# A change to a kernel

A Trainium2 kernel in raw Bass. Each change is traced through the code before it is run; then its result is given, and at the end why.

## The inputs

From the reference program:

~~~python
D_MODEL = 1024
BATCH = 1
SEQ = 2048
DEPTH = 1
DEC_BATCH = 8
DEC_SEQ = 4
PAST_LEN = 16384
PAGE_SIZE = 128
N_META = 16
D_MIX = D_MODEL
D_POOL = D_MIX // 2
D_REC = D_MIX - D_POOL
POOL_WINDOWS = (2, 4, 8, 16)
N_POOL_GROUPS = len(POOL_WINDOWS)
POOL_GROUP = D_POOL // N_POOL_GROUPS
POOL_BUF = max(POOL_WINDOWS) - 1
REC_HEAD_F = 128
N_REC_HEADS = D_REC // REC_HEAD_F
REC_HEAD_I = D_REC // N_REC_HEADS
REC_CHUNK = 64
D_FF = 2816
CONV_W = 3
D_IN = D_POOL + 4 * D_REC
EPS = 1e-6
kernel_name = 'hymba_pool_hgrn2_convffn_step'
_drawn_inputs = setup_inputs
def setup_inputs(seed: int = 0) -> dict:
    key = jax.random.key(seed)
    ks = jax.random.split(key, 21)
    nrm = lambda k, shape, s: jax.random.normal(k, shape, jnp.float32) * s
    return {
        'x_prompt': nrm(ks[0], (BATCH, SEQ, D_MODEL), 1.0),
        'x_sample': nrm(ks[1], (DEC_BATCH, DEC_SEQ, D_MODEL), 1.0),
        'state_pool': nrm(ks[2], (DEPTH, DEC_BATCH, POOL_BUF, D_POOL), 1.0),
        'state_rec': nrm(ks[3], (DEPTH, DEC_BATCH, N_REC_HEADS, REC_HEAD_F, REC_HEAD_I), 0.3),
        'state_conv': nrm(ks[4], (DEPTH, DEC_BATCH, CONV_W - 1, D_FF), 1.0),
        'meta_tokens': nrm(ks[5], (N_META, D_MODEL), 1.0),
        'norm1_g': 1.0 + nrm(ks[6], (DEPTH, D_MODEL), 0.02),
        'w_in': nrm(ks[7], (DEPTH, D_MODEL, D_IN), D_MODEL ** -0.5),
        'w_pool': nrm(ks[8], (DEPTH, N_POOL_GROUPS, POOL_GROUP, POOL_GROUP), POOL_GROUP ** -0.5),
        'pool_scale': 1.0 + nrm(ks[9], (DEPTH, D_POOL), 0.02),
        'lb_raw': nrm(ks[10], (DEPTH, D_REC), 0.1),
        'rec_norm_g': 1.0 + nrm(ks[11], (DEPTH, REC_HEAD_I), 0.02),
        'w_out': nrm(ks[12], (DEPTH, D_MIX, D_MODEL), D_MIX ** -0.5),
        'norm2_g': 1.0 + nrm(ks[13], (DEPTH, D_MODEL), 0.02),
        'w_a': nrm(ks[14], (DEPTH, D_MODEL, D_FF), D_MODEL ** -0.5),
        'w_b': nrm(ks[15], (DEPTH, D_MODEL, D_FF), D_MODEL ** -0.5),
        'conv_w': nrm(ks[16], (DEPTH, CONV_W, D_FF), CONV_W ** -0.5),
        'conv_b': nrm(ks[17], (DEPTH, D_FF), 0.01),
        'w_down': nrm(ks[18], (DEPTH, D_FF, D_MODEL), D_FF ** -0.5),
        'final_g': 1.0 + nrm(ks[19], (D_MODEL,), 0.02),
    }
def setup_inputs(seed=0):
    import zlib
    import numpy as np
    out = dict(_drawn_inputs(seed))
    spreads = {}
    factors = {'meta_tokens': 4.452,
     'pool_scale': 5.268,
     'rec_norm_g': 6.982,
     'norm2_g': 2.751,
     'conv_b': 8.0,
     'final_g': 2.843}
    for name, (base, spread) in spreads.items():
        noise = np.random.default_rng([zlib.crc32(name.encode()), seed]).standard_normal(out[name].shape)
        drawn = base * np.exp(spread * noise) if base else spread * noise
        out[name] = __import__('jax').numpy.asarray(drawn.astype(out[name].dtype))
    for name, factor in factors.items():
        out[name] = (out[name] * factor).astype(out[name].dtype)
    return out
~~~

## The kernel

This version passes the check below. Parts that the changes do not touch are left out, as marked.

~~~python
from contextlib import ExitStack, contextmanager
import numpy as np
import concourse.bass as bass
from concourse import mybir
F32 = mybir.dt.float32
F32R = mybir.dt.float32r
ALU = mybir.AluOpType
ACT = mybir.ActivationFunctionType
P = 128
D_MODEL = 1024
SEQ = 2048
DEC_BATCH = 8
# ... lines 13 to 16 left out
HEADS = 4
# ... lines 18 to 22 left out
HEAD = N_META + SAMPLES
SEQS = 1 + DEC_BATCH
BLOCK = 512
BLOCKS = SEQ // BLOCK
TILES = BLOCK // P
WIDE = HEAD + BLOCK
KD = D_MODEL // P
# ... lines 30 to 44 stand in the diff
C_RESET = C_MASK + (1 + LEVELS) * P
C_HMASK = C_RESET + WIDE
C_SEQ = C_HMASK + (1 + HEAD_LEVELS) * HEAD
# ... lines 48 to 54 stand in the diff
    s, q = np.arange(P)[:, None], np.arange(P)[None, :]
# ... lines 56 to 79 left out
class Order:
    def __init__(self, engine, sem):
        self.engine, self.sem, self.base, self.n = engine, sem, 0, 0
# ... lines 83 to 88 left out
    def loop(self, lo, hi, marks):
        base, n = self.base, self.n
        with self.engine.Fori(lo, hi) as i:
            self.base, self.n = base + n + (i - lo) * marks, 0
            yield i
# ... lines 94 to 100 stand in the diff
            return ctx.enter_context(nc.sbuf_tensor(name, shape, dt))
        def sem(name):
            return ctx.enter_context(nc.semaphore(name))
        h_hi = sb("h_hi", [P, KD, WIDE], F32R)
        h_lo = sb("h_lo", [P, KD, WIDE], F32R)
        x_tok = sb("x_tok", [P, TILES + 1, D_MODEL])
        with nc.sbuf_tensor("w_raw", [P, 4, 2, UNIT], F32) as w_raw:
# ... lines 108 to 112 left out
        with nc.sbuf_tensor("pooled", [P, HEADS, WIDE], F32) as pooled:
            pass
        with nc.sbuf_tensor("h_pair", [P, KD, 2 * HEAD], F32R) as h_pair:
            pass
        act_hi = sb("act_hi", [P, 2, WIDE], F32R)
        act_lo = sb("act_lo", [P, 2, WIDE], F32R)
# ... lines 119 to 125 stand in the diff
        norms = sb("norms", [P, 4, TILES + 1])
        sumsq, var, rstd, rtmp = (norms[:, i, :] for i in range(4))
        osumsq = sb("osumsq", [P, TILES + 1, HEADS])
        ovar = sb("ovar", [P, (TILES + 1) * HEADS])
        orstd = sb("orstd", [P, (TILES + 1) * HEADS])
# ... lines 131 to 133 left out
        o_junk = sb("o_junk", [P, P])
        g_end = sb("g_end", [P, HEADS, TILES])
        arena = sb("arena", [P, 24956])
        ps = ctx.enter_context(nc.psum_tensor("ps", [P, 8, 512], F32))
        ident = tab[:, C_IDENT:C_IDENT + P]
# ... lines 139 to 143 left out
        def part(at, *shape):
            n = int(np.prod(shape))
            v = arena[:, at:at + n]
            if len(shape) == 2:
                return v.rearrange("p (a b) -> p a b", a=shape[0])
            if len(shape) == 3:
                return v.rearrange("p (a b c) -> p a b c", a=shape[0], b=shape[1])
            return v
# ... lines 152 to 155 left out
        fg = part(19488, D_MODEL)
# ... lines 157 to 163 stand in the diff
        f_r = part(14080, 2, WIDE)
        f_one = part(19008, 2, WIDE)
# ... lines 166 to 171 stand in the diff
        kd_tok = part(21598, 2, P)
# ... lines 173 to 201 left out
        w_hi_ready, w_ready, unit_done = sem("w_hi_ready"), sem("w_ready"), sem("unit_done")
        tab_loaded, vec_loaded, small_loaded = sem("tab_loaded"), sem("vec_loaded"), sem("small_loaded")
# ... lines 204 to 211 left out
        xn_ready, hxn_ready, xt_done, hxt_done = sem("xn_ready"), sem("hxn_ready"), sem("xt_done"), sem("hxt_done")
        t32_ready, ht32_ready, h_hi_ready, hh_hi_ready = (
# ... lines 214 to 220 stand in the diff
            sem("pool_in_t"), sem("pool_in_taken"), sem("u_rows_t"), sem("u_rows_ready"))
        dec_ready, dec_exp, kd_ready, eg_ready, qe_ready, lv_ready = (
            sem("dec_ready"), sem("dec_exp"), sem("kd_ready"), sem("eg_ready"), sem("qe_ready"), sem("lv_ready"))
# ... lines 224 to 235 stand in the diff
            sem("ovar_ready"), sem("oguess_ready"), sem("y_ready"), sem("yt_done"), sem("y_hi"), sem("y_taken"))
# ... lines 237 to 255 left out
        def win(w):
            return slice(w * P, (w + 1) * P)
        def main(t):
            return slice(HEAD + P * t, HEAD + P * (t + 1))
# ... lines 260 to 283 left out
        def _(sp):
# ... lines 285 to 289 left out
            def unit(b, slot, u, fours, dst, src):
                if not (isinstance(b, int) and isinstance(u, int) and u < 4):
                    sp.wait_ge(unit_done, b * UNITS + u - 3)
                    if isinstance(b, int):
                        sp.wait_ge(split_stored[slot], 16 * fours)
                    elif isinstance(u, int) and u < 4:
                        sp.wait_ge(split_stored[slot], 16 * (UNITS // 4))
                if not isinstance(b, int):
                    sp.dma_start(w_both[:, slot].rearrange("p a n -> p (a n)").bitcast(F32), split(u)).then_inc(w_loaded[slot], 16)
                    return
                sp.dma_start(dst, src).then_inc(w_loaded[slot], 16)
                if not isinstance(u, int) or u >= 3:
                    keep((slot + 1) % 4, u - 3)
            def raw(slot, k):
                return w_raw[:, slot, 0, :].rearrange("p (k n) -> p k n", k=k)
            w_in_t = w_in.rearrange("(k p) n -> p k n", p=P)
# ... lines 306 to 309 left out
            def body(b):
                for s in range(4):
                    unit(b, s, U_F + s, U_F // 4, raw(s, KD), w_in_t[:, :, 1024 + s * P:1024 + (s + 1) * P])
                for s in range(4):
                    unit(b, s, U_Q + s, U_Q // 4, raw(s, KD), w_in_t[:, :, 512 + s * P:512 + (s + 1) * P])
# ... lines 315 to 330 stand in the diff
                with sp.Fori(0, FT // 2) as j:
                    for s in range(4):
                        src = (wa, wb)[s % 2]
                        unit(b, s, U_UP + 4 * j + s, U_UP // 4 + j, raw(s, KD), src[:, :, bass.ds((2 * j + s // 2) * P, P)])
# ... lines 335 to 351 left out
            def store_y(b):
                for t in range(TILES):
                    sp.wait_ge(out_ready, 4 * b + t + 1)
                    sp.dma_start(y_prompt[bass.ds(b * BLOCK + P * t, P), :], x_tok[:, t, :]).then_inc(y_stored[t], 16)
            sp.dma_start(tab[:, :], tables).then_inc(tab_loaded, 16)
            sp.dma_start(junk[0:V_END, 0:P], vectors).then_inc(vec_loaded, 16)
            for t in range(TILES):
                sp.dma_start(x_tok[:, t, :], x_prompt[P * t:P * (t + 1), :]).then_inc(x_loaded[t], 16)
            sp.dma_start(x_tok[0:N_META, TILES, :], meta_tokens).then_inc(hx_loaded, 16)
            sp.dma_start(x_tok[N_META:HEAD, TILES, :], x_sample).then_inc(hx_loaded, 16)
# ... lines 362 to 368 stand in the diff
                keep(s, UNITS - 4 + s)
            with sp.Fori(1, BLOCKS) as b:
                body(b)
            store_y(BLOCKS - 1)
            for h in range(HEADS):
                sp.wait_ge(s_ready, BLOCKS * HEADS * TILES)
                sp.dma_start(rec_prompt[h], state[:, h, :]).then_inc(stored, 16)
            sp.wait_ge(last_taken, 1)
            sp.dma_start(pool_prompt, last_rows[0:POOL_BUF, :]).then_inc(stored, 16)
            sp.wait_ge(last_taken, 2)
            sp.dma_start(conv_prompt, conv_rows[0:2, :]).then_inc(stored, 16)
# ... lines 380 to 404 left out
        def _(pe):
# ... lines 406 to 416 left out
            def features(s, out, cols):
                w = wslot(s, KD)
                for k in range(KD):
                    last = three(out, (w[0][:, k, :], w[1][:, k, :]), (h_hi[:, k, cols], h_lo[:, k, cols]),
                                 k == 0, k == KD - 1)
                return last
# ... lines 423 to 433 left out
            def head_transposes(w):
                pe.wait_ge(hxn_ready, w + 1)
                for k in range(KD):
# ... lines 437 to 447 stand in the diff
                             k == 0, k == KD - 1)
            def token_tiles(b, u0, banks, hbank, hd, units=range(4)):
                for i in units:
                    weights(b, u0 + i, (u0 + i) % 4, (u0 + i) // 4)
                    w = wslot((u0 + i) % 4, 2)
                    for kk in range(2):
                        for t in range(TILES + hd):
                            cols = main(t) if t < TILES else slice(0, HEAD)
                            out = ps[:, banks[t], :] if t < TILES else ps[0:HEAD, hbank, :]
                            last = token_product(out, cols, 2 * i + kk, kk, w)
                    last.then_inc(unit_done, 1)
# ... lines 459 to 496 left out
            def attention(b, hd):
# ... lines 498 to 514 left out
                def kd_transposed(i):
# ... lines 516 to 523 left out
                    nc.tensor.transpose(ps[:, 5, 0:P], kd[:, h % 2, win(w)], ident).then_inc(kdt_done, 1)
                def outputs(i):
                    h, w, n = i // TILES, i % TILES, 16 * b + i
                    hc = win(h)
# ... lines 528 to 535 stand in the diff
                        pe.wait_ge(s_ready, n)
                    nc.tensor.matmul(o, qe[:, h % 2, win(w)], state[:, h, :], start=False, stop=True).then_inc(o_done, 1)
                    pe.wait_ge(kdt_ready, n + (2 if i + 1 < HEADS * TILES else 1))
                    nc.tensor.matmul(ps[:, 5, P:2 * P], kd_tok[:, i % 2, :], v_tok[:, w, hc], start=True,
# ... lines 540 to 543 left out
                for i in range(HEADS * TILES):
# ... lines 545 to 547 left out
                    if i + 2 < HEADS * TILES:
# ... lines 549 to 566 stand in the diff
                    pe.wait_ge(hops_ready, h + 1)
                    if h:
                        pe.wait_ge(hat_ready, h)
                        pe.wait_ge(hkdt_ready, h)
                    else:
                        pe.wait_ge(v_taken, 4)
# ... lines 573 to 579 left out
                    nc.tensor.transpose(ps[0:HEAD, 5, 0:P], h_kd, ident).then_inc(hkdt_done, 1)
                    if h:
                        pe.wait_ge(u_taken, h)
                    feature_tile(0, U_U + h, h, 6, 7, 1)
# ... lines 584 to 591 stand in the diff
                                         stop=False, skip_group_check=True)
                    nc.tensor.matmul(ps[:, 4, N_META:HEAD], v_tok[0:HEAD, TILES, hc], ha_t[0:HEAD, N_META:HEAD],
# ... lines 594 to 596 left out
                    last.then_inc(hof_done, 1)
                    pe.wait_ge(hkdt_ready, h + 1)
# ... lines 599 to 608 left out
            def body(b, hd):
# ... lines 610 to 612 left out
                for i in range(8):
                    if hd:
                        if i in (2, 3, 4, 5):
                            pe.wait_ge(f_taken, i - 1)
                        if i in (6, 7):
                            pe.wait_ge(q_taken, i - 5)
                    elif i >= 4:
                        pe.wait_ge(f_taken, 4 * b + i - 3)
# ... lines 621 to 634 stand in the diff
                    last.then_inc(pool_in_t, 1)
                    pe.wait_ge(pool_in_taken, 1)
# ... lines 637 to 650 stand in the diff
                if hd:
                    pe.wait_ge(u_taken, 4)
                    for g in range(HEADS):
# ... lines 654 to 682 stand in the diff
                token_tiles(b, U_OUT, banks, bank(0, TILES), hd, range(2, 4))
# ... lines 684 to 687 left out
            def up(b, hd):
# ... lines 689 to 706 left out
                def head_pass(n, r):
                    hi, lo = (w[:, 2 * r:2 * r + 2, :].rearrange("p s (k n) -> p s k n", k=KD) for w in (w_hi, w_lo))
# ... lines 709 to 761 left out
            def down(b, hd):
                for n in range(2):
# ... lines 764 to 789 left out
                    for kk in range(2):
                        weights(b, U_DOWN + 12 * n + 10 + kk, 2 + kk, U_DOWN // 4 + 3 * n + 2)
                        ktile(10, kk, 2 + kk, kk, False, kk == 1).then_inc(unit_done, 1)
            pe.wait_ge(tab_loaded, 16)
# ... lines 794 to 800 stand in the diff
            pe.wait_ge(h_ready, 2 * TILES)
            pe.wait_ge(hh_ready, 1)
# ... lines 803 to 813 left out
        def _(act):
# ... lines 815 to 848 left out
            def head_recurrence(take_u):
                for h in range(HEADS):
# ... lines 851 to 855 left out
                    act.wait_ge(hkdt_done, h + 1)
                    nc.scalar.copy(kd_tok[0:HEAD, 0, :], ps[0:HEAD, 5, 0:P]).then_inc(hkdt_ready, 1)
                    take_u(h)
# ... lines 859 to 867 stand in the diff
            def body(b, hd):
                lo = 0 if hd else HEAD
                one = tab[:, C_RESET + 1:C_RESET + 2]
                for h in range(HEADS):
# ... lines 872 to 878 left out
                    nc.scalar.activation(l2, u, ACT.Ln, scale=lb[:, 0, h:h + 1], bias=one).then_inc(f_ln, 1)
                    own.settle()
                    nc.scalar.activation(r, l1, ACT.Exp, scale=-1.0).then_inc(f_exp, 1)
                for h in range(HEADS):
                    act.wait_ge(unit_done, UNITS * b + U_Q + h + 1)
                    if hd:
                        nc.scalar.activation(q_t[:, h, 0:HEAD], ps[:, 2 + h % 2, 0:HEAD], ACT.Silu)
                    nc.scalar.activation(q_t[:, h, HEAD:WIDE], ps[:, fq_bank(h, hd), :], ACT.Silu).then_inc(q_taken, 1)
# ... lines 887 to 904 stand in the diff
                        act.wait_ge(pooled_ready, 4 * b + g)
# ... lines 906 to 911 left out
                    nc.scalar.copy(u_ext(hd)[:, POOL_BUF:POOL_BUF + BLOCK],
                                   ps[:, 6 if hd else 6 + g % 2, :]).then_inc(u_taken, 1)
                def pool_high(g):
# ... lines 915 to 922 stand in the diff
                else:
# ... lines 924 to 936 stand in the diff
                        u_rows_ready, 16)
                    act.wait_ge(rec_stored, 16 * HEADS)
# ... lines 939 to 944 stand in the diff
# ... lines 945 to 947 left out
                    nc.scalar.copy(kd_tok[:, i % 2, :], ps[:, 5, 0:P]).then_inc(kdt_ready, 1)
                kd_tokens(0)
                for i in range(HEADS * TILES):
                    h, w, n = i // TILES, i % TILES, 16 * b + i
# ... lines 952 to 975 stand in the diff
# ... lines 976 to 1044 left out
                if hd:
                    for half in range(2):
                        act.wait_ge(conv_out_t, half + 1)
                        for i in range(3):
                            m = (4, 4, 3)[i] * P
                            at = (11 * half + 4 * i) * P
# ... lines 1051 to 1056 left out
                def split(n, i, kk, first):
# ... lines 1058 to 1069 left out
                    lo = 0 if hd else HEAD
# ... lines 1071 to 1133 left out
        def _(dve):
# ... lines 1135 to 1154 left out
            def rows(n, w, x, t, bank0, ahead=True):
# ... lines 1156 to 1171 left out
            def head_rows(w):
# ... lines 1173 to 1181 left out
                hi, lo = (h_hi[:, :, 0:HEAD], h_lo[:, :, 0:HEAD]) if w == 0 else (
# ... lines 1183 to 1221 left out
            def forget_gates(b, hd):
                lo = 0 if hd else HEAD
# ... lines 1224 to 1273 left out
            def pool_low(b, hd, g):
# ... lines 1275 to 1283 stand in the diff
                w = WINDOWS[g]
                if hd:
                    dve.wait_ge(pool_in_taken, 1)
                    if g:
                        own.settle()
                        dve.wait_ge(pooled_ready, g)
# ... lines 1290 to 1326 left out
            def head_attention():
# ... lines 1328 to 1333 left out
                for h in range(HEADS):
# ... lines 1335 to 1367 left out
                    own.settle()
# ... lines 1369 to 1377 stand in the diff
                        c = N_META + n * DEC_SEQ + DEC_SEQ - 1
# ... lines 1379 to 1410 left out
            def attention(b, hd):
# ... lines 1412 to 1423 left out
                for i in range(HEADS * TILES):
# ... lines 1425 to 1428 left out
                    if not (isinstance(n, int) and n == 0):
# ... lines 1430 to 1440 stand in the diff
                        head, steps = AHEAD[i]
                        for step in steps:
# ... lines 1443 to 1449 stand in the diff
                     osumsq[:, :, :].rearrange("p t h -> p (t h)"))
# ... lines 1451 to 1469 stand in the diff
                    for t in range(TILES):
                        dve.wait_ge(x_loaded[t], 16 * (b + 1))
                dve.wait_ge(unit_done, UNITS * b + unit)
# ... lines 1473 to 1535 left out
            def down(b, hd):
                lo = 0 if hd else HEAD
# ... lines 1538 to 1577 left out
            def body(b, hd):
# ... lines 1579 to 1581 left out
                    operands(b, h)
# ... lines 1583 to 1590 stand in the diff
                mixer_output(b, hd)
# ... lines 1592 to 1600 left out
            raw = vec[:, V_LB:V_LB + HEADS]
            own.mark(v.tensor_copy(lb[:, 3, :], raw))
            own.settle()
            v.tensor_tensor(lb[:, 0, :], raw, lb[:, 3, :], ALU.subtract).then_inc(vec_ready, 1)
# ... lines 1605 to 1609 left out
            own.mark(v.tensor_tensor(lb[:, 0, :], lb[:, 3, :], lb[:, 3, :], ALU.subtract))
            own.settle()
            own.mark(v.tensor_scalar(lb[:, 1, :], lb[:, 0, :], -1.0, 1.0, ALU.mult, ALU.add))
# ... lines 1613 to 1619 stand in the diff
            with own.loop(1, BLOCKS, 110) as b:
                body(b, 0)
def kernel(x_prompt, x_sample, state_pool, state_rec, state_conv, meta_tokens, norm1_g, w_in, w_pool, pool_scale,
# ... lines 1623 to 1625 left out
    given = {
# ... lines 1627 to 1634 stand in the diff
        "y_prompt": (SEQ, D_MODEL), "y_sample": (SAMPLES, D_MODEL), "pool_prompt": (POOL_BUF, D_POOL),
# ... lines 1636 to 1647 left out
~~~

## The check

Each version is built for the chip and then run in the instruction-level simulator with its race detector on. The run must end, and the outputs must be finite and agree with the reference within bounds. A version can fail by a data race, a semaphore race, a deadlock, NaN or inf, wrong values, a read of memory that it has not written, or a refusal by the build. The simulator fills memory that was never written with NaN and refuses most reads of bytes that still belong to an earlier tile.

## Change 1, to the kernel above

~~~diff
--- before.py
+++ after.py
@@ -30,15 +30,17 @@
 FT = D_FF // P
 UNIT = 1024
 UNITS = 96
-U_F, U_Q, U_GATE, U_V, U_U, U_OUT, U_UP, U_DOWN = 0, 4, 8, 12, 16, 20, 28, 72
+U_F, U_Q, U_V, U_U, U_GATE, U_OUT, U_UP, U_DOWN = 0, 4, 8, 12, 16, 20, 28, 72
 LEVELS = 7
 HEAD_LEVELS = 4
 EXT = POOL_BUF + N_META
 NEXT_AT = 3
-U_BEHIND = {g: g + 1 for g in range(HEADS - 1)}
-POOLED_BEHIND = {0: 0, 1: 1, 2: 2, 11: 3}
-PRODUCT_BEHIND = {10 + g: g for g in range(HEADS)}
-LOW_BEHIND = {11 + g: g for g in range(HEADS)}
+U_BEHIND = {0: 1, 2: 2, 4: 3}
+POOLED_BEHIND = {0: 0, 1: 1, 3: 2, 10: 3}
+GATE_BEHIND = ({5: 0, 7: 1, 8: 2, 10: 3}, {2: 1, 6: 2, 10: 3})
+SILU_BEHIND = {10: 0, 11: 1, 12: 2, 13: 3}
+PRODUCT_BEHIND = {12 + g: g for g in range(HEADS)}
+LOW_BEHIND = {13: (0,), 14: (1,), 15: (2, 3)}
 AHEAD = {TILES * (h - 1) - 2 + n: (h, (2 * n, 2 * n + 1)) for h in (2, 3) for n in range(4)}
 C_IDENT = 0
 C_MASK = C_IDENT + P
@@ -48,7 +50,7 @@
 C_COUNT = C_SEQ + SEQS
 C_TWICE = C_COUNT + len(WINDOWS) * N_META
 C_END = C_TWICE + HEAD
-V_CONV_W, V_CONV_B, V_N1, V_N2, V_LB, V_SCALE, V_END = 0, 66, 88, 96, 104, 108, 112
+V_CONV_W, V_CONV_B, V_N1, V_N2, V_LB, V_SCALE, V_GN, V_END = 0, 66, 88, 96, 104, 108, 112, 113
 def shape_tables():
     t = np.zeros((P, C_END), np.float32)
     t[:, C_IDENT:C_IDENT + P] = np.eye(P)
@@ -94,7 +96,7 @@
             assert self.n == marks, (self.n, marks)
         self.base, self.n = base, n + (hi - lo) * marks
 def trunk_step(nc, x_prompt, x_sample, state_pool, state_rec, state_conv, meta_tokens, vectors, w_in, w_pool,
-               rec_norm_g, w_out, w_a, w_b, w_down, final_g, tables,
+               w_out, w_a, w_b, w_down, final_g, tables,
                y_prompt, y_sample, pool_prompt, rec_prompt, conv_prompt, pool_sample, rec_sample, conv_sample):
     with ExitStack() as ctx:
         def sb(name, shape, dt=F32):
@@ -119,7 +121,6 @@
         tab = sb("tab", [P, C_END])
         vec = sb("vec", [P, V_END])
         wp = sb("wp", [P, HEADS, P])
-        gn = sb("gn", [P, P])
         state = sb("state", [P, HEADS, P])
         conv_hist = sb("conv_hist", [P, FT, 2])
         u_hist = sb("u_hist", [P, HEADS, POOL_BUF])
@@ -157,7 +158,8 @@
         q_t = part(0, HEADS, WIDE)
         k_t = part(2240, HEADS, WIDE)
         g_t = part(4480, HEADS, WIDE)
-        gate = part(6720, TILES + 1, 512)
+        o_tok = part(6720, TILES + 1, 512)
+        gate_t = g_t
         v_tok = part(9280, TILES + 1, 512)
         f_u = part(11840, 2, WIDE)
         f_low = part(12960, 2, WIDE)
@@ -166,6 +168,8 @@
         f_lb = part(20128, 2, WIDE)
         m_lv = [part(11840, LEVELS, BLOCK), part(15424, LEVELS, BLOCK)]
         dec = part(19008, 2, BLOCK)
+        yg = part(14368, 2, 512)
+        hyg = part(13348, HEADS * HEAD)
         u_sum = part(23902, 2, POOL_BUF + BLOCK)
         a_all = part(20062, (1 + LEVELS) * P)
         a_sum = part(21086, 4 * P)
@@ -214,7 +218,8 @@
             sem("t32_ready"), sem("ht32_ready"), sem("h_hi_ready"), sem("hh_hi_ready"))
         h_ready, hh_ready = sem("h_ready"), sem("hh_ready")
         f_taken, f_exp, f_ln, g_ready = sem("f_taken"), sem("f_exp"), sem("f_ln"), sem("g_ready")
-        q_taken, u_taken, gate_taken, v_taken = sem("q_taken"), sem("u_taken"), sem("gate_taken"), sem("v_taken")
+        q_taken, u_taken, v_taken = sem("q_taken"), sem("u_taken"), sem("v_taken")
+        gate_taken, gate_ready, yg_ready, hyg_ready = sem("gate_taken"), sem("gate_ready"), sem("yg_ready"), sem("hyg_ready")
         pooled_ready, pool_done, pool_hi, pool_taken = (
             sem("pooled_ready"), sem("pool_done"), sem("pool_hi"), sem("pool_taken"))
         pool_in_t, pool_in_taken, u_rows_t, u_rows_ready = (
@@ -224,12 +229,12 @@
         a_done, a_masked, at_ready, kdt_done, kdt_ready, o_done, su_done, s_ready = (
             sem("a_done"), sem("a_masked"), sem("at_ready"), sem("kdt_done"), sem("kdt_ready"),
             sem("o_done"), sem("su_done"), sem("s_ready"))
-        o_squared, o_gated = sem("o_squared"), sem("o_gated")
+        o_squared, o_taken = sem("o_squared"), sem("o_taken")
         hdec_ready, hdec_exp, hops_ready, ha_done, hat_ready = (
             sem("hdec_ready"), sem("hdec_exp"), sem("hops_ready"), sem("ha_done"), sem("hat_ready"))
-        hkdt_done, hkdt_ready, hof_done, hof_ready, ho_done, ho_squared, ho_gated = (
+        hkdt_done, hkdt_ready, hof_done, hof_ready, ho_done, ho_squared, ho_taken = (
             sem("hkdt_done"), sem("hkdt_ready"), sem("hof_done"), sem("hof_ready"), sem("ho_done"),
-            sem("ho_squared"), sem("ho_gated"))
+            sem("ho_squared"), sem("ho_taken"))
         v_seq_ready, hs_done, hs_ready, rec_stored = (
             sem("v_seq_ready"), sem("hs_done"), sem("hs_ready"), sem("rec_stored"))
         ovar_ready, oguess_ready, y_ready, yt_done, y_hi, y_taken = (
@@ -315,16 +320,16 @@
                 if not isinstance(b, int):
                     store_y(b - 1)
                 for s in range(4):
-                    unit(b, s, U_GATE + s, U_GATE // 4, raw(s, 2), w_in_t[:, 2 * s:2 * s + 2, 2048:2560])
+                    unit(b, s, U_V + s, U_V // 4, raw(s, 2), w_in_t[:, 2 * s:2 * s + 2, 1536:2048])
                 if not isinstance(b, int):
                     for t in range(TILES):
                         sp.wait_ge(y_stored[t], 16 * b)
                         sp.dma_start(x_tok[:, t, :], x_prompt[bass.ds(b * BLOCK + P * t, P), :]).then_inc(
                             x_loaded[t], 16)
                 for s in range(4):
-                    unit(b, s, U_V + s, U_V // 4, raw(s, 2), w_in_t[:, 2 * s:2 * s + 2, 1536:2048])
+                    unit(b, s, U_U + s, U_U // 4, raw(s, KD), w_in_t[:, :, s * P:(s + 1) * P])
                 for s in range(4):
-                    unit(b, s, U_U + s, U_U // 4, raw(s, KD), w_in_t[:, :, s * P:(s + 1) * P])
+                    unit(b, s, U_GATE + s, U_GATE // 4, raw(s, KD), w_in_t[:, :, 2048 + s * P:2048 + (s + 1) * P])
                 for n in range(2):
                     for s in range(4):
                         unit(b, s, U_OUT + 4 * n + s, U_OUT // 4 + n, raw(s, 2), wout[:, 2 * s:2 * s + 2, n * 512:(n + 1) * 512])
@@ -362,7 +367,6 @@
             sp.dma_start(pool_rows[0:DEC_BATCH * POOL_BUF, :], state_pool.rearrange("n t c -> (n t) c")).then_inc(
                 pool_state_loaded, 16)
             sp.dma_start(wp[:, :, :], w_pool.rearrange("g c d -> c g d")).then_inc(small_loaded, 16)
-            sp.dma_start(gn[:, :], rec_norm_g.broadcast_to([P, P])).then_inc(small_loaded, 16)
             sp.dma_start(pool_sample[:, 0:POOL_BUF - DEC_SEQ, :], state_pool[:, DEC_SEQ:POOL_BUF, :]).then_inc(stored, 16)
             body(0)
             for s in range(1, 4):
@@ -437,11 +441,11 @@
                     last = nc.tensor.transpose(ps[:, 4, k * HEAD:(k + 1) * HEAD], xn[0:HEAD, 0, k * P:(k + 1) * P],
                                                ident[0:HEAD, 0:HEAD])
                 last.then_inc(hxt_done, 1)
-            def feature_tile(b, u, i, bank_main, bank_head, hd):
+            def feature_tile(b, u, i, bank_main, bank_head, hd, at=0):
                 weights(b, u, u % 4, u // 4)
                 last = features(u % 4, ps[:, bank_main, :], MAIN)
                 if hd:
-                    last = features(u % 4, ps[:, bank_head, 0:HEAD], slice(0, HEAD))
+                    last = features(u % 4, ps[:, bank_head, at:at + HEAD], slice(0, HEAD))
                 last.then_inc(unit_done, 1)
             def token_product(out, cols, k, kk, w):
                 return three(out, (h_hi[:, k, cols], h_lo[:, k, cols]), (w[0][:, kk, :], w[1][:, kk, :]),
@@ -528,8 +532,7 @@
                     o = ps[:, 4, 0:P]
                     pe.wait_ge(at_ready, n + 1)
                     if not (isinstance(n, int) and n < 1):
-                        pe.wait_ge(o_squared, n)
-                        pe.wait_ge(o_gated, n)
+                        pe.wait_ge(o_taken, n)
                     for l in range((1 + LEVELS) // 2):
                         nc.tensor.matmul(o, a_sum[:, win(l)], v_tok[:, w, hc], start=l == 0, stop=False)
                     if not (isinstance(n, int) and n < 1):
@@ -549,18 +552,34 @@
                         scores(i + 2)
                     if not hd and i in U_BEHIND:
                         u_tile(b, U_BEHIND[i])
-                    if not hd and i in PRODUCT_BEHIND:
-                        pool_product(b, PRODUCT_BEHIND[i])
+                    if i in GATE_BEHIND[hd]:
+                        gate_tile(b, hd, GATE_BEHIND[hd][i])
+                    if i in PRODUCT_BEHIND:
+                        pool_product(b, hd, PRODUCT_BEHIND[i])
             def u_tile(b, g):
                 if g >= 2:
                     pe.wait_ge(u_taken, 4 * b + g - 1)
+                else:
+                    pe.wait_ge(v_taken, 4 * b + 3 + g)
                 feature_tile(b, U_U + g, g, 6 + g % 2, None, 0)
-            def pool_product(b, g):
+            def gate_tile(b, hd, g):
+                if g < 2:
+                    pe.wait_ge(u_taken, 4 * b + (4 if hd else 3 + g))
+                else:
+                    pe.wait_ge(gate_taken, 4 * b + g - 1)
+                feature_tile(b, U_GATE + g, g, 6 + g % 2, 4, hd, win(2 + g % 2).start)
+            def pool_product(b, hd, g):
                 pe.wait_ge(pooled_ready, 4 * b + g + 1)
-                if g >= 2:
+                if g < 2:
+                    pe.wait_ge(gate_taken, 4 * b + 3 + g)
+                else:
                     pe.wait_ge(pool_taken, 4 * b + g - 1)
-                nc.tensor.matmul(ps[:, 6 + g % 2, :], wp[:, g, :], pooled[:, g, HEAD:WIDE], start=True,
-                                 stop=True).then_inc(pool_done, 1)
+                last = nc.tensor.matmul(ps[:, 6 + g % 2, :], wp[:, g, :], pooled[:, g, HEAD:WIDE], start=True, stop=True)
+                if hd:
+                    at = win(2 + g % 2).start
+                    last = nc.tensor.matmul(ps[:, 4, at:at + HEAD], wp[:, g, :], pooled[:, g, 0:HEAD], start=True,
+                                            stop=True)
+                last.then_inc(pool_done, 1)
             def head_attention():
                 for h in range(HEADS):
                     hc = win(h)
@@ -584,8 +603,7 @@
                     pe.wait_ge(hat_ready, h + 1)
                     pe.wait_ge(rec_state_loaded, 16 * (h + 1))
                     if h:
-                        pe.wait_ge(ho_squared, h)
-                        pe.wait_ge(ho_gated, h)
+                        pe.wait_ge(ho_taken, h)
                     for n in range(DEC_BATCH):
                         c = N_META + n * DEC_SEQ
                         nc.tensor.matmul(ps[:, 4, c:c + DEC_SEQ], s0[:, n, :], h_qe[:, c:c + DEC_SEQ], start=n == 0,
@@ -621,14 +639,11 @@
                     feature_tile(b, i, i, fq_bank(i % 4, hd), 2 + i % 2, hd)
                 if hd:
                     pe.wait_ge(q_taken, 3)
-                token_tiles(b, U_GATE, (4, 5, 6, 7), 2, hd)
+                token_tiles(b, U_V, (4, 5, 6, 7), 2, hd)
                 pe.wait_ge(q_taken, 4 * b + 4)
                 if hd:
-                    pe.wait_ge(gate_taken, 4 * b + 1)
-                token_tiles(b, U_V, (0, 1, 2, 3), 4, hd)
-                pe.wait_ge(gate_taken, 4 * b + 4)
-                if hd:
                     pe.wait_ge(pool_state_loaded, 16)
+                    pe.wait_ge(v_taken, 4)
                     for g in range(HEADS):
                         last = nc.tensor.transpose(ps[:, 6, g * 120:(g + 1) * 120],
                                                    pool_rows[0:120, g * P:(g + 1) * P], ident[0:120, 0:120])
@@ -637,14 +652,6 @@
                     head_attention()
                     pe.wait_ge(hat_ready, HEADS)
                     pe.wait_ge(hs_ready, HEADS)
-                    for g in range(HEADS):
-                        pe.wait_ge(pooled_ready, g + 1)
-                        if g >= 1:
-                            pe.wait_ge(pool_taken, g)
-                        nc.tensor.matmul(ps[:, g % 2, :], wp[:, g, :], pooled[:, g, HEAD:WIDE], start=True, stop=True)
-                        nc.tensor.matmul(ps[:, 2, 0:HEAD], wp[:, g, :], pooled[:, g, 0:HEAD], start=True,
-                                         stop=True).then_inc(pool_done, 1)
-                    pe.wait_ge(pool_taken, 4)
                 else:
                     u_tile(b, 0)
                     pe.wait_ge(v_taken, 4 * b + 4)
@@ -654,29 +661,27 @@
                         last = nc.tensor.transpose(ps[0:SAMPLES, 3, g * P:(g + 1) * P],
                                                    u_rows[:, g * SAMPLES:(g + 1) * SAMPLES], ident)
                     last.then_inc(u_rows_t, 1)
-                    pe.wait_ge(ho_squared, HEADS)
-                    pe.wait_ge(ho_gated, HEADS)
+                    pe.wait_ge(ho_taken, HEADS)
                     pe.wait_ge(u_rows_ready, 1)
+                    gate_tile(0, 1, 0)
                 attention(b, hd)
                 pe.wait_ge(a_masked, 16 * b + 16)
                 pe.wait_ge(pool_taken, 4 * b + 4)
-                if hd:
-                    pe.wait_ge(o_gated, 16)
-                    pe.wait_ge(o_squared, 16)
+                pe.wait_ge(o_taken, 16 * b + 16)
                 banks = [bank(0, t) for t in range(TILES)]
                 token_tiles(b, U_OUT, banks, bank(0, TILES), hd, range(2))
                 for t in range(TILES):
                     pe.wait_ge(y_ready, 4 * b + t + 1)
                     if t >= 2:
-                        pe.wait_ge(y_taken, 4 * b + t - 1)
+                        pe.wait_ge(yg_ready, 4 * b + t - 1)
                     for h in range(HEADS):
-                        last = nc.tensor.transpose(ps[:, 6 + t % 2, h * P:(h + 1) * P], gate[:, t, h * P:(h + 1) * P], ident)
+                        last = nc.tensor.transpose(ps[:, 6 + t % 2, h * P:(h + 1) * P], o_tok[:, t, h * P:(h + 1) * P], ident)
                     last.then_inc(yt_done, 1)
                 if hd:
                     pe.wait_ge(s_ready, 16)
                     for h in range(HEADS):
                         last = nc.tensor.transpose(ps[:, 5, h * HEAD:(h + 1) * HEAD],
-                                                   gate[0:HEAD, TILES, h * P:(h + 1) * P], ident[0:HEAD, 0:HEAD])
+                                                   o_tok[0:HEAD, TILES, h * P:(h + 1) * P], ident[0:HEAD, 0:HEAD])
                     last.then_inc(hxt_done, 1)
                     pe.wait_ge(hh_ready, 2)
                 pe.wait_ge(y_taken, 4 * b + 4)
@@ -794,7 +799,7 @@
             pe.wait_ge(vec_loaded, 16)
             nc.tensor.transpose(ps[:, 0, 0:V_END], junk[0:V_END, 0:P], ident[0:V_END, 0:V_END]).then_inc(setup_t, 1)
             pe.wait_ge(setup_done, 1)
-            pe.wait_ge(small_loaded, 32)
+            pe.wait_ge(small_loaded, 16)
             for t in range(TILES):
                 row_transposes(0, t, 2 * (t % 2), 2)
             head_transposes(0)
@@ -859,9 +864,11 @@
                     act.wait_ge(hof_done, h + 1)
                     nc.scalar.copy(o_feat, ps[:, 4, 0:HEAD]).then_inc(hof_ready, 1)
                     act.wait_ge(ho_done, h + 1)
+                    nc.scalar.copy(o_tok[0:HEAD, TILES, win(h)], ps[0:HEAD, 4, 0:P]).then_inc(ho_taken, 1)
+                    act.wait_ge(ho_taken, h + 1)
                     if h:
                         act.wait_ge(ho_squared, h)
-                    nc.scalar.activation(o_junk[0:HEAD, :], ps[0:HEAD, 4, 0:P], ACT.Square,
+                    nc.scalar.activation(o_junk[0:HEAD, :], o_tok[0:HEAD, TILES, win(h)], ACT.Square,
                                          accum_out=osumsq[0:HEAD, TILES, h:h + 1]).then_inc(ho_squared, 1)
                     act.wait_ge(hs_ready, h + 1)
                     act.dma_start(rec_sample[:, h].rearrange("n d v -> d n v"), s0).then_inc(rec_stored, 16)
@@ -887,18 +894,21 @@
                 nc.scalar.preload_act_table_set("natural_log_exp_and_others")
                 for h in range(1 if hd else 2):
                     decays(b, h, range(1 + LEVELS))
-                nc.scalar.preload_act_table(ACT.Silu)
-                act.wait_ge(unit_done, UNITS * b + U_GATE + 4)
-                if hd:
-                    nc.scalar.activation(gate[0:HEAD, TILES, :], ps[0:HEAD, 2, :], ACT.Silu)
+                act.wait_ge(unit_done, UNITS * b + U_V + 4)
+                if hd:
+                    nc.scalar.copy(v_tok[0:HEAD, TILES, :], ps[0:HEAD, 2, :])
                 for t in range(TILES):
-                    nc.scalar.activation(gate[:, t, :], ps[:, 4 + t, :], ACT.Silu).then_inc(gate_taken, 1)
-                nc.scalar.preload_act_table_set("natural_log_exp_and_others")
-                act.wait_ge(unit_done, UNITS * b + U_V + 4)
-                if hd:
-                    nc.scalar.copy(v_tok[0:HEAD, TILES, :], ps[0:HEAD, 4, :])
-                for t in range(TILES):
-                    nc.scalar.copy(v_tok[:, t, :], ps[:, t, :]).then_inc(v_taken, 1)
+                    nc.scalar.copy(v_tok[:, t, :], ps[:, 4 + t, :]).then_inc(v_taken, 1)
+                def take_gate(g):
+                    act.wait_ge(unit_done, UNITS * b + U_GATE + g + 1)
+                    act.wait_ge(eg_ready, 4 * b + g + 1)
+                    if hd:
+                        at = win(2 + g % 2).start
+                        nc.scalar.copy(gate_t[:, g, 0:HEAD], ps[:, 4, at:at + HEAD])
+                    nc.scalar.copy(gate_t[:, g, HEAD:WIDE], ps[:, 6 + g % 2, :]).then_inc(gate_taken, 1)
+                def silu(g):
+                    act.wait_ge(gate_taken, 4 * b + g + 1)
+                    nc.scalar.activation(gate_t[:, g, lo:WIDE], gate_t[:, g, lo:WIDE], ACT.Silu).then_inc(gate_ready, 1)
                 def take_u(g):
                     act.wait_ge(unit_done, UNITS * b + U_U + g + 1)
                     if g:
@@ -915,8 +925,9 @@
                     act.wait_ge(pool_done, 4 * b + g + 1)
                     sc = vec[:, V_SCALE + g:V_SCALE + g + 1]
                     if hd:
-                        nc.scalar.activation(h_hi[:, g, 0:HEAD], ps[:, 2, 0:HEAD], ACT.Copy, scale=sc)
-                    nc.scalar.activation(h_hi[:, g, HEAD:WIDE], ps[:, g % 2 if hd else 6 + g % 2, :], ACT.Copy,
+                        at = win(2 + g % 2).start
+                        nc.scalar.activation(h_hi[:, g, 0:HEAD], ps[:, 4, at:at + HEAD], ACT.Copy, scale=sc)
+                    nc.scalar.activation(h_hi[:, g, HEAD:WIDE], ps[:, 6 + g % 2, :], ACT.Copy,
                                          scale=sc).then_inc(pool_hi, 1)
                 if hd:
                     act.wait_ge(pool_in_taken, 1)
@@ -924,13 +935,10 @@
                     act.wait_ge(hout_ready, 17)
                 if hd:
                     head_recurrence(take_u)
-                    for g in range(HEADS):
-                        pool_high(g)
                 else:
                     take_u(0)
                 if hd:
                     act.wait_ge(u_rows_t, 1)
-                    act.wait_ge(pool_taken, 4)
                     nc.scalar.copy(pool_rows[0:SAMPLES, :], ps[0:SAMPLES, 3, :]).then_inc(u_rows_ready, 1)
                     act.wait_ge(u_rows_ready, 1)
                     act.dma_start(pool_sample[:, POOL_BUF - DEC_SEQ:POOL_BUF, :], pool_rows[0:SAMPLES, :]).then_inc(
@@ -939,6 +947,7 @@
                     act.wait_ge(ho_squared, HEADS)
                     act.wait_ge(u_rows_ready, 17)
                 if hd:
+                    take_gate(0)
                     decays(b, 1, range(1 + LEVELS))
                 def kd_tokens(i):
                     n = 16 * b + i
@@ -952,24 +961,34 @@
                     if i + 1 < HEADS * TILES:
                         kd_tokens(i + 1)
                     act.wait_ge(o_done, n + 1)
+                    nc.scalar.copy(o_tok[:, w, win(h)], ps[:, 4, 0:P]).then_inc(o_taken, 1)
+                    act.wait_ge(o_taken, n + 1)
                     if not (isinstance(n, int) and n == 0):
                         act.wait_ge(o_squared, n)
-                    nc.scalar.activation(o_junk[:, :], ps[:, 4, 0:P], ACT.Square,
+                    nc.scalar.activation(o_junk[:, :], o_tok[:, w, win(h)], ACT.Square,
                                          accum_out=osumsq[:, w, h:h + 1]).then_inc(o_squared, 1)
                     if not hd and i in U_BEHIND:
                         take_u(U_BEHIND[i])
                     if i in AHEAD:
                         decays(b, *AHEAD[i])
-                    if not hd and i in PRODUCT_BEHIND:
+                    if i in GATE_BEHIND[hd]:
+                        take_gate(GATE_BEHIND[hd][i])
+                    if i == min(SILU_BEHIND) - 1:
+                        nc.scalar.preload_act_table(ACT.Silu)
+                    if i in SILU_BEHIND:
+                        silu(SILU_BEHIND[i])
+                    if i == max(SILU_BEHIND):
+                        nc.scalar.preload_act_table_set("natural_log_exp_and_others")
+                    if i in PRODUCT_BEHIND:
                         pool_high(PRODUCT_BEHIND[i])
                 root_guess(ovar[:, :], orstd[:, :], ovar_ready, b + 1, oguess_ready)
                 for t in range(TILES):
-                    act.wait_ge(yt_done, 4 * b + t + 1)
-                    nc.scalar.copy(h_hi[:, 4:8, main(t)], ps[:, 6 + t % 2, :].rearrange("p (k n) -> p k n", k=4)).then_inc(
+                    act.wait_ge(yg_ready, 4 * b + t + 1)
+                    nc.scalar.copy(h_hi[:, 4:8, main(t)], yg[:, t % 2, :].rearrange("p (k n) -> p k n", k=4)).then_inc(
                         y_hi, 1)
                 if hd:
-                    act.wait_ge(hxt_done, 2)
-                    nc.scalar.copy(h_hi[:, 4:8, 0:HEAD], ps[:, 5, 0:4 * HEAD].rearrange("p (k n) -> p k n", k=4)
+                    act.wait_ge(hyg_ready, 1)
+                    nc.scalar.copy(h_hi[:, 4:8, 0:HEAD], hyg.rearrange("p (k n) -> p k n", k=4)
                                    ).then_inc(hh_hi_ready, 1)
                 act.wait_ge(hsquared, 1 if hd else 3)
                 for t in range(TILES):
@@ -1275,9 +1294,10 @@
                 dve.wait_ge(pool_hi, 4 * b + g + 1)
                 sc = vec[:, V_SCALE + g:V_SCALE + g + 1]
                 if hd:
-                    v.scalar_tensor_tensor(out=h_lo[:, g, 0:HEAD], in0=ps[:, 2, 0:HEAD], scalar=sc,
+                    at = win(2 + g % 2).start
+                    v.scalar_tensor_tensor(out=h_lo[:, g, 0:HEAD], in0=ps[:, 4, at:at + HEAD], scalar=sc,
                                            in1=h_hi[:, g, 0:HEAD].bitcast(F32), op0=ALU.mult, op1=ALU.subtract)
-                v.scalar_tensor_tensor(out=h_lo[:, g, HEAD:WIDE], in0=ps[:, g % 2 if hd else 6 + g % 2, :], scalar=sc,
+                v.scalar_tensor_tensor(out=h_lo[:, g, HEAD:WIDE], in0=ps[:, 6 + g % 2, :], scalar=sc,
                                        in1=h_hi[:, g, HEAD:WIDE].bitcast(F32), op0=ALU.mult,
                                        op1=ALU.subtract).then_inc(pool_taken, 1)
             def pool_group(b, hd, g):
@@ -1369,9 +1389,6 @@
                     v.tensor_reduce(ha_t[0:HEAD, :], ha_all[0:HEAD, :].rearrange("p (l t) -> p t l", t=HEAD),
                                     mybir.AxisListType.X, ALU.add).then_inc(hat_ready, 1)
                     pool_group(0, 1, h)
-                    dve.wait_ge(ho_squared, h + 1)
-                    gt = gate[0:HEAD, TILES, h * P:(h + 1) * P]
-                    v.tensor_tensor(gt, gt, ps[0:HEAD, 4, 0:P], ALU.mult).then_inc(ho_gated, 1)
                     dve.wait_ge(hs_done, h + 1)
                     v.tensor_copy(state[:, h, :], ps[:, 1, 0:P])
                     for n in range(DEC_BATCH):
@@ -1430,11 +1447,8 @@
                         dve.wait_ge(s_ready, n)
                     v.scalar_tensor_tensor(out=state[:, h, :], in0=state[:, h, :], scalar=g_end[:, h, w:w + 1],
                                            in1=ps[:, 5, P:2 * P], op0=ALU.mult, op1=ALU.add).then_inc(s_ready, 1)
-                    gt = gate[:, w, win(h)]
-                    dve.wait_ge(o_squared, n + 1)
-                    v.tensor_tensor(gt, gt, ps[:, 4, 0:P], ALU.mult).then_inc(o_gated, 1)
-                    if not hd and i in LOW_BEHIND:
-                        pool_low(b, hd, LOW_BEHIND[i])
+                    for g in LOW_BEHIND.get(i, ()):
+                        pool_low(b, hd, g)
                     if not hd and i in POOLED_BEHIND:
                         pool_group(b, hd, POOLED_BEHIND[i])
                     if i in AHEAD:
@@ -1443,7 +1457,7 @@
                             operand(b, head, step)
             def mixer_output(b, hd):
                 dve.wait_ge(o_squared, 16 * b + 16)
-                dve.wait_ge(o_gated, 16 * b + 16)
+                dve.wait_ge(gate_ready, 4 * b + HEADS)
                 if hd:
                     dve.wait_ge(ho_squared, HEADS)
                 root(ovar[:, :], orstd[:, :], ortmp[:, :], 1.0 / P, ovar_ready, oguess_ready, b + 1,
@@ -1451,19 +1465,31 @@
                 for t in (list(range(TILES)) if not hd else [TILES] + list(range(TILES))):
                     rows = slice(0, P) if t < TILES else slice(0, HEAD)
                     for h in range(HEADS):
-                        gt = gate[rows, t, h * P:(h + 1) * P]
-                        last = v.scalar_tensor_tensor(out=gt, in0=gt, scalar=orstd[rows, 4 * t + h:4 * t + h + 1],
-                                                      in1=gn[rows, :], op0=ALU.mult, op1=ALU.mult)
+                        ot = o_tok[rows, t, win(h)]
+                        last = v.tensor_scalar(ot, ot, orstd[rows, 4 * t + h:4 * t + h + 1], None, ALU.mult)
                     if t < TILES:
                         last.then_inc(y_ready, 1)
+                gcol = vec[:, V_GN:V_GN + 1]
+                def gated(t):
+                    dve.wait_ge(yt_done, 4 * b + t + 1)
+                    v.scalar_tensor_tensor(out=yg[:, t % 2, :].rearrange("p (k n) -> p k n", k=4),
+                                           in0=ps[:, 6 + t % 2, :].rearrange("p (k n) -> p k n", k=4), scalar=gcol,
+                                           in1=gate_t[:, :, main(t)], op0=ALU.mult, op1=ALU.mult).then_inc(yg_ready, 1)
+                gated(0)
                 for t in range(TILES):
+                    if t + 1 < TILES:
+                        gated(t + 1)
                     dve.wait_ge(y_hi, 4 * b + t + 1)
-                    v.tensor_tensor(h_lo[:, 4:8, main(t)], ps[:, 6 + t % 2, :].rearrange("p (k n) -> p k n", k=4),
+                    v.tensor_tensor(h_lo[:, 4:8, main(t)], yg[:, t % 2, :].rearrange("p (k n) -> p k n", k=4),
                                     h_hi[:, 4:8, main(t)].bitcast(F32), ALU.subtract).then_inc(y_taken, 1)
                 if hd:
+                    hy = hyg.rearrange("p (k n) -> p k n", k=4)
+                    dve.wait_ge(hxt_done, 2)
+                    v.scalar_tensor_tensor(out=hy, in0=ps[:, 5, 0:4 * HEAD].rearrange("p (k n) -> p k n", k=4), scalar=gcol,
+                                           in1=gate_t[:, :, 0:HEAD], op0=ALU.mult, op1=ALU.mult).then_inc(hyg_ready, 1)
                     dve.wait_ge(hh_hi_ready, 2)
-                    v.tensor_tensor(h_lo[:, 4:8, 0:HEAD], ps[:, 5, 0:4 * HEAD].rearrange("p (k n) -> p k n", k=4),
-                                    h_hi[:, 4:8, 0:HEAD].bitcast(F32), ALU.subtract).then_inc(hh_ready, 1)
+                    v.tensor_tensor(h_lo[:, 4:8, 0:HEAD], hy, h_hi[:, 4:8, 0:HEAD].bitcast(F32), ALU.subtract).then_inc(
+                        hh_ready, 1)
             def half_residual(b, hd, n, unit, ready, hready):
                 c = slice(n * 512, (n + 1) * 512)
                 if ready is x1_ready and n == 0:
@@ -1583,8 +1609,6 @@
                 if hd:
                     pool_states()
                     head_attention()
-                    for g in range(HEADS):
-                        pool_low(b, hd, g)
                     dve.wait_ge(hs_ready, HEADS)
                     operands(b, 1)
                 attention(b, hd)
@@ -1613,7 +1637,7 @@
             own.mark(v.tensor_scalar(lb[:, 2, :], lb[:, 0, :], 0.0, None, ALU.is_le))
             own.settle()
             v.tensor_scalar(f_rest, lb[:, 1, :], -1.0, None, ALU.mult).then_inc(setup_done, 1)
-            dve.wait_ge(small_loaded, 32)
+            dve.wait_ge(small_loaded, 16)
             dve.wait_ge(tab_loaded, 16)
             first_norm()
             body(0, 1)
@@ -1627,8 +1651,8 @@
         "x_prompt": x_prompt[0], "x_sample": np.reshape(x_sample, (SAMPLES, D_MODEL)), "state_pool": state_pool[0],
         "state_rec": state_rec[0], "state_conv": state_conv[0], "meta_tokens": meta_tokens,
         "vectors": np.concatenate([np.reshape(v, (-1, P)) for v in
-                                   (conv_w, conv_b, norm1_g, norm2_g, lb_raw, pool_scale)]),
-        "w_in": w_in[0], "w_pool": w_pool[0], "rec_norm_g": rec_norm_g, "w_out": w_out[0], "w_a": w_a[0],
+                                   (conv_w, conv_b, norm1_g, norm2_g, lb_raw, pool_scale, rec_norm_g)]),
+        "w_in": w_in[0], "w_pool": w_pool[0], "w_out": w_out[0], "w_a": w_a[0],
         "w_b": w_b[0], "w_down": w_down[0], "final_g": final_g, "tables": shape_tables(),
     }
     outs = {
~~~

### Trace

1. The diff in order:
- Units become V=8, U=12, GATE=16. New BEHIND tables, with GATE_BEHIND indexed by `hd`. V_GN=112, V_END=113.
- `rec_norm_g` and `gn` leave. `o_tok` takes gate's arena words 6720..9280, `gate_t` aliases `g_t` (4480..6720), and `yg` (14368..15392) and `hyg` (13348..13540) are new.
- Semaphores `o_taken`, `ho_taken`, `gate_ready`, `yg_ready` and `hyg_ready` are added; the gated ones leave.
- SP streams V, U, then GATE as feature units. `small_loaded` is 16.
- PE: `feature_tile` gains `at`; `gate_tile` and `pool_product` use bank 6+g%2, and for hd also bank 4 at column 256 or 384. Outputs wait `o_taken`. V goes to banks 4..7, with its head rows in bank 2.
- ACT: copies o to `o_tok`, squares from there, then runs take_gate, silu and pool_high.
- DVE: no o gating; pool_low moves; mixer_output scales tokens, then gates the transposed tiles.

2. Do the unit numbers agree? SP sends V as two-k-tile units over columns 1536:2048, U as KD units over 0:512, and gate as KD units over 2048:2560. PE consumes V, U0..U3, then G0..G3. For b>=1 the U tiles come before attention and at i=0,2,4, and the gates at 5,7,8,10. For hd, U runs in head attention, G0 before attention, and the rest at 2,6,10. Both match the stream order, and every base is a multiple of 4, so the slots agree.

3. Is there a cycle for b>=1?
- u_tile(2) at i=2 waits u_taken 4b+1, given before attention. u_tile(3) at i=4 waits 4b+2, given by ACT at i=0.
- Gate 0 at i=5 waits u_taken 4b+3 (ACT i=2). Gate 1 at i=7 waits 4b+4 (ACT i=4). Gate 2 at 8 waits gate_taken 4b+1 (ACT 5). Gate 3 at 10 waits 4b+2 (ACT 7).
- Product 0 at 12 waits gate_taken 4b+3, product 1 waits 4b+4, product 2 at 14 waits pool_taken 4b+1 (DVE 13), product 3 at 15 waits 4b+2 (DVE 14). DVE at 15 takes low 2 and 3, needing ACT's high 2 at i=14 and high 3 at i=15.
No loop closes on itself.

4. Does `gate_t` overwrite live decay data? Head 2's decays run on ACT at i=2..5 and head 3's at 6..9. take_gate(2) comes at 6 (hd) or 8, and take_gate(3) at 10. take_gate also has `act.wait_ge(eg_ready, 4 * b + g + 1)`. Heads 0 and 1 have their decays issued before their gates: hd take_gate(0) follows head_recurrence, which waited `hs_ready` for all four heads. The level operand bodies are left out, but the printed order is consistent.

5. V and setup. The vector table has 113 rows, below 128, and `junk[0:V_END]` and the transpose follow V_END; the new row is one [1,128]. V in bank 6 is released to U by v_taken 4b+3 and bank 7 by 4b+4. The hd transposes into bank 6 wait `v_taken, 4`. The single remaining small DMA gives 16, and both waits say 16.

6. mixer_output. yg slot 0 is rewritten by gated(2), after DVE's low part for t=0, which itself waited y_hi 4b+1. PE reuses bank 6 at t=2 after yg_ready 4b+1, the only read of that bank. hyg goes ACT to DVE through hyg_ready and hh_hi_ready. Both buffers lie in m_lv[0], whose last user is head 2. Each elementwise op has one PSUM tensor input and a [P,1] scalar. No `own.mark` changed, so 110 still holds.

7. pool_high writes h_hi k=0..3 while gate tiles read h_hi. Is that ordered? G3 precedes every product on PE, and MATMULs complete in program order, so pool_done covers it. Closed.

8. Bank 4 in the hd pass. Output i goes to `o = ps[:, 4, 0:P]`, and ACT reads it after o_done by `nc.scalar.copy(o_tok[:, w, win(h)], ps[:, 4, 0:P])`. At i=2, PE then runs scores(4) and gate_tile(1), whose head part writes ps[:,4,384:432]. Is the copy of o(2) finished? gate_tile waits only `u_taken` 4, long met. At i=6, gate_tile(2) waits gate_taken 1, met before attention. `kdt_ready` n+2 comes from kd_tokens(i+1), which ACT issues before that copy. Nothing printed orders ACT's read of bank 4 with PE's write of bank 4. The bytes differ, but the bank and all four quadrants are the same.

9. The reverse direction. After gate_tile(2) raises unit_done, ACT reads `ps[:, 4, at:at + HEAD]` (256..304). PE moves to outputs(7), which waits at_ready 8 and `o_taken` 7. ACT gave o_taken 7 before take_gate(2), so PE may write columns 0:128 of bank 4 during that read. At i=12, ACT's pool_high(0) reads bank 4 after pool_done 1 while outputs(13) needs only o_taken 13, already given. At i=13, DVE's pool_low(0) reads the same bank; outputs(14) has no `pool_taken` wait, and pool_product(2), which has one, comes after outputs(14).

10. Do disjoint columns save this? The Trainium skill's PSUM page says that two engines on one bank and quadrant at once collide even at disjoint columns, and that the guard must be by bank, not address. The kernel keeps that rule elsewhere: PE waits kdt_ready n+2 before writing ps[:,5,P:2P], though the matmul's data needs only n+1, and the removed DVE gating waited o_squared n+1 only to keep two reads of bank 4 apart. Formerly the hd pool products sat in banks 0..2, outside attention.

11. Has_written bits: a gate's start=True in bank 4 falls between complete o groups, since outputs(i) has ended with stop. Values are not disturbed by that.

12. Weighing: unit order, waits, lifetimes and values trace clean where printed. The one fault found is bank 4, shared in the hd pass among PE, ACT and DVE with no o_taken wait before gate_tile or pool_product, and no gate_taken, pool_hi or pool_taken wait before the next outputs. The first unordered pair may be take_gate(0) against outputs(0), or gate_tile(1) against the copy of o(2). Whether the pairs overlap depends on timing, and the hidden waits in lines 498 to 523 could order some of them. The forecast is a PSUM bank conflict, reported as a data race.

Verdict before the run: it fails with a data race (chance of passing: 38 in 100).

### Result

The version failed with a data race.

~~~text
PsumBankConflict: PSUM bank conflict (core 0): PE WRITE(ps) and the earlier Activation READ(ps) both use PSUM bank 4, partitions 0-31, and nothing orders them: the earlier instruction is Activation instruction #123 and engine PE is only synchronized with Activation instructions through #122.
Prior Instruction I-7001 : ACT TensorCopy wait:S[o_done]>=3 out=[dt.float32@arena_set+7744:[[24956, 128], [1, 128]]] in=[dt.float32@ps_set+2048:[[4096, 128], [1, 128]]]  update:S[o_taken]++1
Current Instruction I-2403 :  PE Matmult out=[dt.float32@ps_set+2432:[[4096, 128], [1, 48]]] in=[dt.float32r@h_hi_set:[[4480, 128], [1, 48]], dt.float32r@w_both_set+3072:[[8192, 128], [1, 128]]] start_tensor_calc=True stop_tensor_calc=False tile_size=(128, 128) tile_position=(0, 0) 
~~~

## Trying a fix

Steps 8 and 9 found this. PE's 48-column write at `ps_set+2432` is `gate_tile(1)` at column 384 of bank 4; ACT instruction #123 is the copy of o(2), while PE knows only #122. The repair needs waits both before the head writes and before the next output.

~~~diff
--- before.py
+++ after.py
@@ -41,5 +41,5 @@
 SILU_BEHIND = {10: 0, 11: 1, 12: 2, 13: 3}
 PRODUCT_BEHIND = {12 + g: g for g in range(HEADS)}
-LOW_BEHIND = {13: (0,), 14: (1,), 15: (2, 3)}
+LOW_BEHIND = ({13: (0,), 14: (1,), 15: (2, 3)}, {i: (g,) for i, g in PRODUCT_BEHIND.items()})
 AHEAD = {TILES * (h - 1) - 2 + n: (h, (2 * n, 2 * n + 1)) for h in (2, 3) for n in range(4)}
 C_IDENT = 0
@@ -534,4 +534,8 @@
                     if not (isinstance(n, int) and n < 1):
                         pe.wait_ge(o_taken, n)
+                    if hd:
+                        pe.wait_ge(gate_taken, 1 + sum(j < i for j in GATE_BEHIND[1]))
+                        if i > min(PRODUCT_BEHIND):
+                            pe.wait_ge(pool_taken, i - min(PRODUCT_BEHIND))
                     for l in range((1 + LEVELS) // 2):
                         nc.tensor.matmul(o, a_sum[:, win(l)], v_tok[:, w, hc], start=l == 0, stop=False)
@@ -553,4 +557,6 @@
                     if not hd and i in U_BEHIND:
                         u_tile(b, U_BEHIND[i])
+                    if hd and (i in GATE_BEHIND[1] or i in PRODUCT_BEHIND):
+                        pe.wait_ge(o_taken, i + 1)
                     if i in GATE_BEHIND[hd]:
                         gate_tile(b, hd, GATE_BEHIND[hd][i])
@@ -1448,5 +1454,5 @@
                     v.scalar_tensor_tensor(out=state[:, h, :], in0=state[:, h, :], scalar=g_end[:, h, w:w + 1],
                                            in1=ps[:, 5, P:2 * P], op0=ALU.mult, op1=ALU.add).then_inc(s_ready, 1)
-                    for g in LOW_BEHIND.get(i, ()):
+                    for g in LOW_BEHIND[hd].get(i, ()):
                         pool_low(b, hd, g)
                     if not hd and i in POOLED_BEHIND:
~~~

In the hd pass every head write to bank 4 now follows the copy of o(i), and the next output follows `gate_taken` or `pool_taken`. Low part g moves to the step of its product, because at 13 DVE would first need outputs(13), which now waits for low 0. The new risk is a deadlock if scores(14) needs a mask that DVE makes after low 0; the left-out lines likely need only tile 12. A pass is more likely than not. Chance of passing: 77 in 100.

The patched version failed with a data race.

~~~text
RaceCondition: Single-core race (core 0)
WRITE(arena) without proper synchronization with prior op READ(arena) which is DVE instruction #454, but this WRITE is only synchronized with DVE instructions through #452.
Prior Instruction I-9610 : DVE TensorTensor wait:S[y_hi]>=1 out=[dt.float32r@h_lo_set+2288:[[4480, 128], [560, 4], [1, 128]]] in=[dt.float32@arena_set+14368:[[24956, 128], [1, 512]], dt.float32@h_hi_set+2288:[[4480, 128], [560, 4], [1, 128]]] op=AluOpType.subtract  update:S[y_taken]++1
[cut]
~~~

### A second try, on top of the first

The bank 4 conflict no longer appears, so the first patch closed it and a fault that it hid now shows. DVE instruction #454 is the low part of t=0, reading 512 words at arena 14368, `yg` slot 0, and raising `y_taken`. The message is cut before the writer; the printed order makes it likely `gated(2)`, which rewrites slot 0. `gated(0)` as #452, `gated(1)` as #453 and the low part as #454 fit: the writer's waits reach back only to #452, through `yg_ready` 1. Program order on DVE does not show that #454 has finished, so step 6 accepted too little. The change's two-slot `yg` set this off. Before each reuse DVE has to wait for `y_taken` of tile t-2; `gated(3)` on slot 1 has the same slip. `hyg` is written once and needs nothing.

~~~diff
--- before.py
+++ after.py
@@ -1479,4 +1479,6 @@
                 def gated(t):
                     dve.wait_ge(yt_done, 4 * b + t + 1)
+                    if t >= 2:
+                        dve.wait_ge(y_taken, 4 * b + t - 1)
                     v.scalar_tensor_tensor(out=yg[:, t % 2, :].rearrange("p (k n) -> p k n", k=4),
                                            in0=ps[:, 6 + t % 2, :].rearrange("p (k n) -> p k n", k=4), scalar=gcol,
~~~

`gated(2)` waits for `y_taken` 4b+1 and `gated(3)` for 4b+2, both raised by low parts issued earlier on DVE, so no cycle arises. Slots reused in the next block are covered by PE's wait for `y_taken` 4b+4 and DVE's later waits on `unit_done`. No mark is added, so 110 holds. The remaining risk is another hidden reuse in the arena, most likely in the blocks from b=1 on, which the run may not have reached. Chance of passing: 80 in 100.

The patched version passed the check.

The run confirms that with `y_taken` waited, `gated(2)` and `gated(3)` pass, and that neither the bank waits nor the hd low parts deadlock; the patched version was not run on a chip. The patches cure both faults. The `o_taken` wait also holds back the main parts in banks 6 and 7, an overlap given up. No bank hunk was tested alone. The first forecast's "every head write to bank 4" is false for `gate_tile(0, 1, 0)`, which follows `ho_taken`. The forecasts guessed at left-out lines.

## Why change 1 failed

The deciding rule is in the PSUM page of the Trainium skill: two engines may not use one bank × quadrant at once, even at disjoint columns. Before the change the hd pool products sat in banks 0 to 2 and the gate had its own token phase, so bank 4 held only o during attention. By the page an overlap on a chip raises PSUM_COLLISION and can corrupt the read; not run.

The second fault has another rule: the detector does not take DVE's program order as proof that an earlier read has finished before a later write to the same bytes. The low parts used to read PSUM directly, and PE waited `y_taken` 4b+t-1 before it refilled the bank. The change replaced that wait by `yg_ready`, which guards the bank, and left the new `yg` slots with no wait of their own. The run shows that the check refuses this order; it does not show that a chip would overwrite a slot before DVE's earlier read of it ends.

The trace in hindsight. Step 8 decided the first fault, naming the reported pair. Nothing in the trace found the second.
False:
- Step 6 took "after DVE's low part for t=0" as enough for the rewrite of slot 0; it holds as issue order only, and the run refused it.
- Step 6, "Each elementwise op has one PSUM tensor input": the scaling of `ot` and the low parts from `yg` and `hy` have none.
- Step 6, "hyg goes ACT to DVE through hyg_ready": DVE raises `hyg_ready` and ACT waits on it.
- Step 12, "unit order, waits, lifetimes and values trace clean where printed": the wait missing before the reuse of `yg` shows in the printed lines.
- Step 12, "no o_taken wait before gate_tile": `outputs(2)` waits 2; 3 was missing.

The doubt about lines 498 to 523 is settled for o(2). The reverse pairs of step 9 and take_gate(0) against `outputs(0)` went unreported; the patched version orders them all. Step 4 rested on left-out operand bodies. Step 8's "waits only `u_taken` 4" holds for the printed lines of `gate_tile`; `feature_tile` also calls `weights`, whose body is left out.

To carry over. When a tile is moved into spare columns of a PSUM bank that another engine is still reading, check that a wait, direct or through a chain of waits, puts that read before the write, and that one puts the new reader before the next access to the bank by another engine; disjoint columns do not help, while another bank or other quadrants do. When a new buffer is put between two stages, check that a wait, direct or through a chain of waits, or an explicit drain orders each reuse of its slots after the last reader; this check asks for it even where reader and writer are one engine, as with DVE here.
